# A change to a kernel

A Trainium2 kernel in Tile. Each change is traced through the code before it is run; then its result is given, and at the end why.

## The inputs

From the reference program:

~~~python
D_MODEL = 1024
BATCH = 1
SEQ = 512
DEPTH = 2
HEAD_DIM = 64
ROPE_THETA = 10000.0
NORM_EPS = 1e-6
BLOCK = 128
A_HEADS = 6
IDX_HEADS = 8
IDX_DIM = 64
TOPK_MAX = 256
B_GROUPS = ((128, 1), (512, 4), (2048, 16))
B_HEADS_PER_GROUP = 4
B_HEADS = B_HEADS_PER_GROUP * len(B_GROUPS)
C_HEADS = 8
C_KV_HEADS = 2
C_WINDOW = 128
N_BRANCHES = 3
D_FF = 4 * D_MODEL
IN_WIDTHS = (A_HEADS * HEAD_DIM, HEAD_DIM, HEAD_DIM,
             IDX_HEADS * IDX_DIM, IDX_DIM, IDX_HEADS,
             B_HEADS * HEAD_DIM, B_HEADS * HEAD_DIM, B_HEADS * HEAD_DIM,
             C_HEADS * HEAD_DIM, C_KV_HEADS * HEAD_DIM, C_KV_HEADS * HEAD_DIM,
             N_BRANCHES * D_MODEL)
IN_WIDTH = sum(IN_WIDTHS)
kernel_name = "hybrid_gated_dsa_dilated_sinkswa"
_drawn_inputs = setup_inputs
def setup_inputs(seed: int = 0) -> dict:
    key = jax.random.key(seed)
    ks = jax.random.split(key, 15)
    def normal(k, shape, scale):
        return jax.random.normal(k, shape, jnp.float32) * scale
    def gain(k, shape):
        return 1.0 + 0.05 * jax.random.normal(k, shape, jnp.float32)
    x = normal(ks[0], (BATCH, SEQ, D_MODEL), 1.0)
    positions = jnp.tile(jnp.arange(SEQ, dtype=jnp.int32)[None, :], (BATCH, 1))
    return {
        "x": x,
        "positions": positions,
        "attn_norm": gain(ks[1], (DEPTH, D_MODEL)),
        "w_in": normal(ks[2], (DEPTH, D_MODEL, IN_WIDTH), D_MODEL ** -0.5),
        "idx_k_norm": gain(ks[3], (DEPTH, IDX_DIM)),
        "sinks": normal(ks[4], (DEPTH, C_HEADS), 0.5),
        "w_a": normal(ks[5], (DEPTH, A_HEADS * HEAD_DIM, D_MODEL), (A_HEADS * HEAD_DIM) ** -0.5),
        "w_b": normal(ks[6], (DEPTH, B_HEADS_PER_GROUP * HEAD_DIM, D_MODEL), (B_HEADS_PER_GROUP * HEAD_DIM) ** -0.5),
        "w_c": normal(ks[7], (DEPTH, C_HEADS * HEAD_DIM, D_MODEL), (C_HEADS * HEAD_DIM) ** -0.5),
        "w_o": normal(ks[8], (DEPTH, D_MODEL, D_MODEL), D_MODEL ** -0.5),
        "mlp_norm": gain(ks[9], (DEPTH, D_MODEL)),
        "w_up": normal(ks[10], (DEPTH, D_MODEL, D_FF), D_MODEL ** -0.5),
        "w_down": normal(ks[11], (DEPTH, D_FF, D_MODEL), D_FF ** -0.5),
        "final_norm": gain(ks[12], (D_MODEL,)),
    }
def setup_inputs(seed=0):
    import zlib
    import numpy as np
    out = dict(_drawn_inputs(seed))
    spreads = {}
    factors = {'idx_k_norm': 3.559, 'sinks': 8.0}
    for name, (base, spread) in spreads.items():
        noise = np.random.default_rng([zlib.crc32(name.encode()), seed]).standard_normal(out[name].shape)
        drawn = base * np.exp(spread * noise) if base else spread * noise
        out[name] = __import__('jax').numpy.asarray(drawn.astype(out[name].dtype))
    for name, factor in factors.items():
        out[name] = (out[name] * factor).astype(out[name].dtype)
    return out
~~~

## The kernel

This version passes the check below.

~~~python
import math
from fractions import Fraction
from contextlib import ExitStack
from itertools import chain
import numpy as np
import concourse.bacc as _bacc
import concourse.bass as bass
import concourse.tile as tile
from concourse import mybir
from concourse._compat import with_exitstack
from concourse.bass_utils import run_bass_kernel_spmd
from concourse.masks import make_identity
F32 = mybir.dt.float32
F32R = mybir.dt.float32r
BF16 = mybir.dt.bfloat16
I32 = mybir.dt.int32
AF = mybir.ActivationFunctionType
ALU = mybir.AluOpType
P = 128
T = 512
NT = 4
D = 1024
NK = 8
HD = 64
DEPTH = 2
EPS = 1e-6
NEG = -1.0e30
TAKEN = -3.0e38
TOPK = 128
SC = 0.125
OFF_A, OFF_IQ, OFF_IK = 0, 512, 1024
OFF_BQ, OFF_BK, OFF_BV = 1096, 1864, 2632
OFF_CQ, OFF_CK = 3400, 3912
OFF_G = 4168
def f32(ap):
    return ap.bitcast(F32)
class Trunk:
    def __init__(self, ctx, tc, ins, out, dbg=None):
        self.tc, self.nc, self.ins, self.out = tc, tc.nc, ins, out
        self.dbg = dbg or {}
        pool = lambda n, **kw: ctx.enter_context(tc.tile_pool(name=n, **kw))
        self.cp = pool("cp", bufs=1)
        self.sb = pool("sb", bufs=2)
        self.ps = pool("ps", bufs=2, space=bass.MemoryType.PSUM)
        self.dr = pool("dr", bufs=1, space=bass.MemoryType.DRAM)
        self.n = 0
        self.late = []
    def uid(self, s):
        self.n += 1
        return f"{s}_{self.n}"
    BUFS = dict(a=15, raw=4, hi=5, lo=5, t=6, sg=4, pt=3, lg=3, st=24, mb=3)
    def st(self, shape, tag, dt=F32, bufs=None):
        return self.sb.tile(shape, dt, tag=tag, name=self.uid(tag), bufs=bufs or self.BUFS[tag])
    def arena(self, shape, dt=F32R):
        return self.st(shape, "a", dt)
    def psum(self, shape, tag):
        return self.ps.tile(shape, F32, tag=tag, name=self.uid("ps" + tag),
                            bufs=dict(g=3, l=2, t=2, o=1)[tag])
    def dump(self, name, ap):
        if name in self.dbg:
            self.nc.sync.dma_start(self.dbg[name], ap)
    def make_ident(self):
        self.ident = self.cp.tile([P, P], F32, name="ident")
        make_identity(self.nc, self.ident)
    def norm_consts(self):
        self.mhalf = self.cp.tile([P, 1], F32, name="mhalf")
        self.nc.gpsimd.memset(self.mhalf, -0.5)
    def masks(self):
        nc, cp = self.nc, self.cp
        w = self.st([P, 4, P], "t")
        nc.gpsimd.memset(w, 0.0)
        le, gt, ge, d16 = (w[:, i, :] for i in range(4))
        tri = lambda o, pat, cm, base: nc.gpsimd.affine_select(
            out=o, in_=o, pattern=[[pat, P]], compare_op=ALU.is_ge, fill=NEG,
            base=base, channel_multiplier=cm)
        tri(le, -1, 1, 0)
        tri(gt, 1, -1, -1)
        tri(ge, 1, -1, 0)
        it = self.st([P, P], "t", I32)
        nc.gpsimd.iota(it, pattern=[[-1, P]], base=P, channel_multiplier=1)
        nc.vector.tensor_scalar(it, it, 3, None, op0=ALU.bitwise_and)
        nc.vector.tensor_copy(d16, it)
        nc.vector.tensor_scalar(d16, d16, 0.5, NEG, op0=ALU.is_gt, op1=ALU.mult)
        tri(d16, -1, 1, 0)
        self.m_le = cp.tile([P, P], BF16, name="m_le")
        nc.vector.tensor_copy(self.m_le, le)
        self.m_c = cp.tile([P, 2, P], BF16, name="m_c")
        self.m_b0 = cp.tile([P, 2, P], BF16, name="m_b0")
        self.m_b1 = cp.tile([P, 2, P], BF16, name="m_b1")
        for m, x, y in ((self.m_c, gt, le), (self.m_b0, ge, le), (self.m_b1, le, d16)):
            nc.vector.tensor_copy(m[:, 0, :], x)
            nc.vector.tensor_copy(m[:, 1, :], y)
        sel = cp.tile([4, 2, P], F32, name="sel")
        nc.gpsimd.memset(sel, 1.0)
        for pr in range(2):
            s2 = sel[:, pr, :]
            nc.gpsimd.affine_select(out=s2, in_=s2, pattern=[[1, P]], compare_op=ALU.is_ge,
                                    fill=0.0, base=pr * P, channel_multiplier=-64)
            nc.gpsimd.affine_select(out=s2, in_=s2, pattern=[[-1, P]], compare_op=ALU.is_ge,
                                    fill=0.0, base=63 - pr * P, channel_multiplier=64)
        self.sel = cp.tile([4, 2, P], F32R, name="selr")
        nc.vector.tensor_copy(self.sel, sel)
    def load_positions(self):
        pos = self.cp.tile([P, NT], I32, name="pos")
        self.nc.sync.dma_start(pos, self.ins["positions"].rearrange("o (b p) -> p (o b)", p=P))
        return pos
    def inverse_freqs(self):
        inv = self.cp.tile([P, 32], F32, name="inv")
        vals = (10000.0 ** (-np.arange(32) / 32)).astype(np.float32)
        for i in range(32):
            self.nc.gpsimd.memset(inv[:, i : i + 1], float(vals[i]))
        return inv
    def rope_turns(self, pos, inv):
        v = self.nc.vector
        n = NT * 32
        keep = lambda dt=F32: self.arena([P, n], dt)
        posf = self.cp.tile([P, NT], F32, name="posf")
        yield v.tensor_copy(posf, pos)
        ang = keep()
        yield v.tensor_tensor(
            ang.rearrange("p (b d) -> p b d", d=32), inv.unsqueeze(1).to_broadcast([P, NT, 32]),
            posf.unsqueeze(2).to_broadcast([P, NT, 32]), op=ALU.mult)
        whole = keep(I32)
        yield v.tensor_copy(whole, ang)
        parts = self.arena([P, 4, n], I32)
        yield v.tensor_scalar(parts[:, 0, :], whole, 255, None, op0=ALU.bitwise_and)
        for j in (1, 2):
            yield v.tensor_scalar(parts[:, j, :], whole, 8 * j, 255, op0=ALU.arith_shift_right, op1=ALU.bitwise_and)
        yield v.tensor_scalar(parts[:, 3, :], whole, 24, None, op0=ALU.arith_shift_right)
        pf = self.arena([P, 4, n], F32)
        yield v.tensor_copy(pf, parts)
        wf = keep()
        yield v.tensor_copy(wf, whole)
        s1, s2 = keep(), keep()
        yield v.tensor_tensor(s2, ang, wf, op=ALU.subtract)
        yield v.tensor_scalar(s2, s2, float(np.float32(1 / (2 * math.pi))), None, op0=ALU.mult)
        inv2pi = Fraction(INV_2PI_NUM, 1 << 160)
        for j in range(4):
            c = (inv2pi * (1 << (8 * j))) % 1
            c1 = Fraction(round(c * (1 << 14)), 1 << 14)
            p = pf[:, j, :]
            if j == 0:
                yield v.tensor_scalar(s1, p, float(c1), None, op0=ALU.mult)
            else:
                yield v.scalar_tensor_tensor(s1, p, float(c1), s1, op0=ALU.mult, op1=ALU.add)
            yield v.scalar_tensor_tensor(s2, p, float(np.float32(float(c - c1))), s2, op0=ALU.mult, op1=ALU.add)
        near = keep()
        def wrap(x):
            yield v.tensor_scalar(near, x, ROUND, ROUND, op0=ALU.add, op1=ALU.subtract)
            yield v.tensor_tensor(x, x, near, op=ALU.subtract)
        yield from wrap(s1)
        yield v.tensor_tensor(s1, s1, s2, op=ALU.add)
        yield from wrap(s1)
        q = keep()
        yield v.tensor_scalar(near, s1, 0.25, None, op0=ALU.is_gt)
        yield v.scalar_tensor_tensor(q, s1, 0.25, near, op0=ALU.add, op1=ALU.subtract)
        self.turns = (s1, q)
    def rope_sines(self, s1, s2):
        nc, cp = self.nc, self.cp
        self.cos = cp.tile([P, NT, 64], F32, name="cos")
        self.sin = cp.tile([P, NT, 64], F32, name="sin")
        two_pi = float(np.nextafter(np.float32(2 * math.pi), np.float32(0)))
        s1v, s2v = (s.rearrange("p (b d) -> p b d", d=32) for s in (s1, s2))
        nc.scalar.activation(self.sin[:, :, 32:64], s1v, AF.Sin, scale=two_pi)
        nc.scalar.activation(self.sin[:, :, 0:32], s1v, AF.Sin, scale=-two_pi)
        for h in range(2):
            nc.scalar.activation(self.cos[:, :, h * 32 : h * 32 + 32], s2v, AF.Sin, scale=two_pi)
    def square_sum(self, h, half):
        nc = self.nc
        ss = self.st([P, 1], "st")
        junk = self.st([P, T], "sg")
        nc.scalar.activation(junk, h[:, half * T : half * T + T], AF.Square, accum_out=ss)
        if half == 0:
            nc.vector.tensor_scalar(ss, ss, D * EPS, None, op0=ALU.add)
        return ss
    def norm(self, h, gb, ss0=None):
        nc = self.nc
        ss0 = ss0 if ss0 is not None else self.square_sum(h, 0)
        ss1 = self.square_sum(h, 1)
        ms = self.st([P, 1], "st")
        nc.vector.tensor_scalar(ms, ss1, ss0, 1.0 / D, op0=ALU.add, op1=ALU.mult)
        rs = self.st([P, 1], "st")
        nc.gpsimd.tensor_tensor(rs, ms, self.mhalf, op=ALU.pow)
        yield
        for half in range(2):
            u = self.st([P, T], "t")
            s = slice(half * T, half * T + T)
            nc.vector.scalar_tensor_tensor(u, h[:, s], rs, gb[:, s], op0=ALU.mult, op1=ALU.mult)
            yield u
    def gain(self, ap):
        gb = self.arena([P, D], F32)
        self.nc.sync.dma_start(gb, ap.partition_broadcast(P))
        return gb
    def norm_T_steps(self, h, gb, tb, uT, ss0=None, late=False):
        nc = self.nc
        halves = self.norm(h, gb, ss0)
        next(halves)
        yield
        if late:
            halves = list(halves)
            yield
        pss = [self.transposes(u, 4) for u in halves]
        yield
        for half, ps in enumerate(pss):
            hi = uT["hi"][:, half * 4 : half * 4 + 4, tb * P : (tb + 1) * P]
            lo = uT["lo"][:, half * 4 : half * 4 + 4, tb * P : (tb + 1) * P]
            nc.scalar.copy(hi, ps)
            nc.vector.tensor_tensor(lo, ps, f32(hi), op=ALU.subtract)
        yield
    def norm_T(self, *args):
        g = self.norm_T_steps(*args, late=True)
        next(g)
        next(g)
        self.late.append(g)
    def catch_up(self):
        for g in self.late:
            run(g)
        self.late = []
    def load(self, parts, width, lo_eng=None):
        nc = self.nc
        raw = self.st([P, 1024], "raw")
        for dst, src in parts:
            nc.sync.dma_start(dst(raw), src)
        hi = self.st([P, 1024], "hi", F32R)
        lo = self.st([P, 1024], "lo", F32R)
        nc.scalar.copy(hi[:, :width], raw[:, :width])
        (lo_eng or nc.vector).tensor_tensor(lo[:, :width], raw[:, :width], f32(hi[:, :width]), op=ALU.subtract)
        return hi, lo
    def load_chunk(self, w, k0, nk, cols, pool_tiles=()):
        n = sum(c for _, c in cols)
        out = []
        for k in range(k0, k0 + nk, 2):
            parts = []
            off = 0
            for c0, c in cols:
                def dst(raw, off=off, c=c):
                    return raw[:, : 2 * n].rearrange("p (k n) -> p k n", k=2)[:, :, off : off + c]
                parts.append((dst, w[k * P : (k + 2) * P, c0 : c0 + c].rearrange("(k p) n -> p k n", p=P)))
                off += c
            hi, lo = self.load(parts, 2 * n, self.nc.gpsimd if (k - k0) // 2 in pool_tiles else None)
            for i in range(2):
                out.append((hi[:, i * n : (i + 1) * n], lo[:, i * n : (i + 1) * n]))
        return out
    def mm3(self, out, lhs, rhs, start, stop):
        nc = self.nc
        (lh, ll), (rh, rl) = lhs, rhs
        nc.tensor.matmul(out, lh, rh, start=start, stop=False)
        nc.tensor.matmul(out, lh, rl, start=False, stop=False)
        nc.tensor.matmul(out, ll, rh, start=False, stop=stop)
    def gemm_tok(self, uT, w, cols, tbs, evac, wk=None, pool_tiles=(3,)):
        n = sum(c for _, c in cols)
        wk = wk or self.load_chunk(w, 0, NK, cols, pool_tiles)
        post = None
        for tb in tbs:
            ps = self.psum([P, T], "g")
            for k in range(NK):
                lhs = tuple(uT[x][:, k, tb * P : (tb + 1) * P] for x in ("hi", "lo"))
                self.mm3(ps[:, :n], lhs, wk[k], k == 0, k == NK - 1)
            self.catch_up()
            nxt = evac(tb, ps)
            if post is not None:
                post()
            post = nxt
            yield
        if post is not None:
            post()
            yield
    def rope(self, src, tb, nh, dup=1):
        nc = self.nc
        x = src.rearrange("p (h two d) -> p h two d", two=2, d=32)
        c = self.cos[:, tb : tb + 1, :].to_broadcast([P, nh, 64])
        s = self.sin[:, tb : tb + 1, :].rearrange("p o (two d) -> p o two d", two=2).to_broadcast([P, nh, 2, 32])
        t1 = self.st([P, T], "t")
        t2 = self.st([P, T], "t")
        v1 = t1[:, : nh * 64].rearrange("p (h d) -> p h d", d=64)
        v2 = t2[:, : nh * 64].rearrange("p (h two d) -> p h two d", two=2, d=32)
        nc.vector.tensor_tensor(v1, src.rearrange("p (h d) -> p h d", d=64), c, op=ALU.mult)
        nc.vector.tensor_tensor(v2, x[:, :, ::-1, :], s, op=ALU.mult)
        v2 = t2[:, : nh * 64].rearrange("p (h d) -> p h d", d=64)
        if dup == 1:
            self.last_dve = nc.vector.tensor_tensor(v1, v1, v2, op=ALU.add)
            return t1
        o = self.st([P, T], "t")
        ov = o[:, : nh * dup * 64].rearrange("p (h e d) -> p h e d", e=dup, d=64)
        nc.vector.tensor_tensor(
            ov, v1.unsqueeze(2).to_broadcast([P, nh, dup, 64]),
            v2.unsqueeze(2).to_broadcast([P, nh, dup, 64]), op=ALU.add)
        return o
    def transposes(self, src, n):
        ps = self.psum([P, 4, P], "t")
        for i in range(n):
            self.nc.tensor.transpose(ps[:, i, :], src[:, i * P : (i + 1) * P], self.ident)
        return ps
    def stack_q(self, roped, nh):
        nc = self.nc
        q = self.arena([P, 8, P])[:, :nh, :]
        np_ = nh // 2
        ps = self.transposes(roped, np_)
        for e in range(2):
            src = ps[e * 64 : e * 64 + 64, :np_, :]
            hi = q[0:64, e::2, :]
            nc.scalar.copy(hi, src)
            nc.vector.tensor_tensor(q[64:128, e::2, :], src, f32(hi), op=ALU.subtract)
        return q
    def dup_k(self, roped, n, tb, dst):
        nc = self.nc
        ps = self.transposes(roped, n)
        for i in range(n):
            hi = dst[i][:, 0, tb * P : (tb + 1) * P]
            nc.scalar.copy(hi, ps[:, i, :])
            nc.vector.tensor_tensor(dst[i][:, 1, tb * P : (tb + 1) * P], ps[:, i, :], f32(hi), op=ALU.subtract)
    def stack_v(self, src, dst):
        nc = self.nc
        nc.scalar.copy(dst[:, 0:64], src)
        nc.vector.tensor_tensor(dst[:, 64:128], src, f32(dst[:, 0:64]), op=ALU.subtract)
    def qk(self, out, q, k, c0, n):
        nc = self.nc
        nc.tensor.matmul(out, q, k[:, 0, c0 : c0 + n], start=True, stop=False)
        nc.tensor.matmul(out, q, k[:, 1, c0 : c0 + n], start=False, stop=True)
    def softmax(self, ps_list, masks, n, init=None, sink=None, normalize=True):
        nc = self.nc
        nh = len(ps_list)
        lg = self.st([P, 1024], "lg")
        nm = self.st([P, 4], "st")
        den = self.st([P, 4], "st")
        for i, ps in enumerate(ps_list):
            li = lg[:, i * n : (i + 1) * n]
            self.last_dve = nc.vector.tensor_tensor_reduce(
                out=li, in0=ps, in1=masks[i], scale=-SC, scalar=init[i] if init else 3.0e38,
                op0=ALU.add, op1=ALU.min, accum_out=nm[:, i : i + 1])
        for i in range(nh):
            li = lg[:, i * n : (i + 1) * n]
            nc.scalar.activation(li, li, AF.Exp, bias=nm[:, i : i + 1], scale=-1.0, accum_out=den[:, i : i + 1])
        if sink is not None:
            es = self.st([P, 4], "st")
            nc.vector.tensor_tensor(es[:, :nh], sink, nm[:, :nh], op=ALU.add)
            nc.scalar.activation(es[:, :nh], es[:, :nh], AF.Exp)
            nc.vector.tensor_tensor(den[:, :nh], den[:, :nh], es[:, :nh], op=ALU.add)
        if normalize:
            rd = self.st([P, 4], "st")
            nc.vector.reciprocal(rd[:, :nh], den[:, :nh])
            for i in range(nh):
                li = lg[:, i * n : (i + 1) * n]
                if i % 2:
                    nc.scalar.mul(li, li, rd[:, i : i + 1])
                else:
                    nc.vector.tensor_scalar(li, li, rd[:, i : i + 1], None, op0=ALU.mult)
        return lg, nm, den
    def split_pt(self, ps, n):
        nc = self.nc
        pt = self.st([P, 2, T], "pt", F32R)
        nc.scalar.copy(pt[:, 0, :n], ps)
        self.last_dve = nc.vector.tensor_tensor(pt[:, 1, :n], ps, f32(pt[:, 0, :n]), op=ALU.subtract)
        return pt
    def av_shared(self, pts, vs, n):
        nc = self.nc
        ps = self.psum([P, T], "o")
        for i, (pt, v) in enumerate(zip(pts, vs)):
            nc.tensor.matmul(ps[:, :n], v, pt[:, 0, :n], start=i == 0, stop=False)
            nc.tensor.matmul(ps[:, :n], v, pt[:, 1, :n], start=False, stop=i == len(pts) - 1)
        return ps
    def put_o(self, ps, heads, qb, oT):
        nc = self.nc
        n = len(heads) * P
        t = self.st([P, T], "t")
        nc.scalar.copy(t[0:64, :n], ps[64:128, :n])
        for i, hd in enumerate(heads):
            o = oT(hd // 2)[(hd % 2) * 64 : (hd % 2) * 64 + 64, qb * P : (qb + 1) * P]
            nc.vector.tensor_tensor(o, ps[0:64, i * P : (i + 1) * P], t[0:64, i * P : (i + 1) * P], op=ALU.add)
    def idx_project(self, uT, w, wk=None):
        self.iq = {}
        def ev(tb, ps):
            r = self.rope(ps, tb, 8)
            def post():
                self.iq[tb] = self.stack_q(r, 8)
            return post
        yield from self.gemm_tok(uT, w, [(OFF_IQ, 512)], range(1, NT), ev, wk)
    def small_project(self, uT, w, l):
        nc = self.nc
        self.ikd = self.arena([P, 2, T])
        self.ckd = [self.arena([P, 2, T]) for _ in range(2)]
        self.cv = self.arena([P, NT, 2, P])
        self.iw = {}
        def ev(tb, ps):
            sq = self.st([P, 64], "st64", bufs=4)
            ss = self.st([P, 1], "st")
            nc.scalar.activation(sq, ps[:, 0:64], AF.Square, accum_out=ss)
            ms = self.st([P, 1], "st")
            nc.vector.tensor_scalar(ms, ss, 1.0 / HD, EPS, op0=ALU.mult, op1=ALU.add)
            rs = self.st([P, 1], "st")
            nc.gpsimd.tensor_tensor(rs, ms, self.mhalf, op=ALU.pow)
            ikn = self.st([P, 64], "st64", bufs=4)
            nc.vector.scalar_tensor_tensor(ikn, ps[:, 0:64], rs, self.ikg[l], op0=ALU.mult, op1=ALU.mult)
            iw = self.st([P, 8], "iw", bufs=8)
            nc.vector.tensor_scalar(iw, ps[:, 64:72], float(np.float32(8 ** -0.5)), None, op0=ALU.mult)
            self.iw[tb] = iw
            ck = self.rope(ps[:, 72:200], tb, 2, dup=2)
            for g in range(2):
                self.stack_v(ps[:, 200 + 64 * g : 264 + 64 * g], self.cv[:, tb, g, :])
            ik = self.rope(ikn, tb, 1, dup=2)
            def post():
                self.dup_k(ck, 2, tb, self.ckd)
                self.dup_k(ik, 1, tb, [self.ikd])
            return post
        yield from self.gemm_tok(uT, w, [(OFF_IK, 72), (OFF_CK, 256)], (1, 2, 3, 0), ev)
    def idx_score(self):
        nc = self.nc
        self.score = {}
        a2, a1 = self.arena([P, D], F32), self.arena([P, D], F32)
        accs = {3: a2[:, 0:T], 2: a1[:, 0:T], 1: a2[:, T:D]}
        for qb in (3, 2, 1):
            n = (qb + 1) * P
            acc = accs[qb]
            for h in range(8):
                ps = self.psum([P, T], "l")
                self.qk(ps[:, :n], self.iq[qb][:, h, :], self.ikd, 0, n)
                rel = self.st([P, T], "t")
                nc.scalar.activation(rel[:, :n], ps[:, :n], AF.Relu, scale=SC)
                wcol = self.iw[qb][:, h : h + 1]
                if h == 0:
                    nc.vector.tensor_scalar(acc[:, :n], rel[:, :n], wcol, None, op0=ALU.mult)
                else:
                    nc.vector.scalar_tensor_tensor(acc[:, :n], rel[:, :n], wcol, acc[:, :n], op0=ALU.mult, op1=ALU.add)
                yield
            dg = acc[:, qb * P : n]
            nc.vector.tensor_tensor(dg, dg, self.m_le, op=ALU.add)
            self.score[qb] = acc
            self.dump(f"score{qb}", acc)
            yield
    def topk(self):
        nc = self.nc
        self.mask_a = {0: self.m_le}
        for qb in (1, 2, 3):
            n = (qb + 1) * P
            acc = self.score[qb]
            for r in range(TOPK // 8):
                m8 = self.st([P, 8], "m8", bufs=4)
                with self.tc.issue_after(self.last_dve.ins):
                    nc.vector.max(out=m8, in_=acc[:, :n])
                    nc.vector.match_replace(out=acc[:, :n], in_to_replace=m8, in_values=acc[:, :n], imm_value=TAKEN)
                yield
            mb = self.st([P, T], "mb", BF16)
            nc.vector.tensor_scalar(mb[:, :n], acc[:, :n], -2.0e38, NEG, op0=ALU.is_gt, op1=ALU.mult)
            self.mask_a[qb] = mb
            yield
    def a_project(self, uT, w):
        self.aq = {}
        self.akd = self.arena([P, 2, T])
        self.av = self.arena([P, NT, P])
        def ev(tb, ps):
            self.stack_v(ps[:, 448:512], self.av[:, tb, :])
            r = self.rope(ps[:, :448], tb, 7)
            k2 = self.st([P, T], "t")
            self.nc.vector.tensor_copy(
                k2[:, :P].rearrange("p (e d) -> p e d", e=2),
                r[:, 384:448].unsqueeze(1).to_broadcast([P, 2, 64]))
            def post():
                self.dup_k(k2, 1, tb, [self.akd])
                self.aq[tb] = self.stack_q(r, 6)
            return post
        yield from self.gemm_tok(uT, w, [(OFF_A, 512)], range(NT), ev)
    def a_attend(self):
        nc = self.nc
        self.oA = [self.arena([P, 2, T], F32), self.arena([P, 2, T], F32)]
        oT = lambda p: self.oA[p // 2][:, p % 2, :]
        def unit(qb, h0):
            n = (qb + 1) * P
            lgs, pts = [], []
            def logits():
                for hs in ((h0, h0 + 1), (h0 + 2,)):
                    pss = []
                    for h in hs:
                        ps = self.psum([P, T], "l")
                        self.qk(ps[:, :n], self.aq[qb][:, h, :], self.akd, 0, n)
                        pss.append(ps[:, :n])
                    lg, _, _ = self.softmax(pss, [self.mask_a[qb][:, :n]] * len(hs), n)
                    lgs.extend(lg[:, i * n : (i + 1) * n] for i in range(len(hs)))
            def transpose():
                for sb in range(qb + 1):
                    ps = self.psum([P, 4, P], "t")
                    for i in range(3):
                        nc.tensor.transpose(ps[:, i, :], lgs[i][:, sb * P : (sb + 1) * P], self.ident)
                    pts.append(self.split_pt(ps.rearrange("p h q -> p (h q)")[:, : 3 * P], 3 * P))
            def values():
                ps = self.av_shared(pts, [self.av[:, sb, :] for sb in range(qb + 1)], 3 * P)
                self.put_o(ps, [h0, h0 + 1, h0 + 2], qb, oT)
            return logits, transpose, values
        yield from pipeline([unit(qb, h0) for qb in range(NT) for h0 in (0, 3)])
    def c_project(self, uT, w):
        self.cq = {}
        def ev(tb, ps):
            r = self.rope(ps, tb, 8)
            def post():
                self.cq[tb] = self.stack_q(r, 8)
            return post
        yield from self.gemm_tok(uT, w, [(OFF_CQ, 512)], range(NT), ev)
    def c_attend(self, l):
        nc = self.nc
        nc.gpsimd.tensor_scalar(self.nsink[l], self.sink[l], -1.0, None, op0=ALU.mult)
        self.oC = [self.arena([P, 2, T], F32), self.arena([P, 2, T], F32)]
        oT = lambda p: self.oC[p // 2][:, p % 2, :]
        def unit(qb, g):
            b0 = max(qb - 1, 0)
            nb = qb - b0 + 1
            n = nb * P
            mask = self.m_c.rearrange("p b c -> p (b c)")[:, 2 * P - n :]
            lgs, pts = [], []
            def logits():
                pss = []
                for i in range(4):
                    if i % 2 == 0:
                        ps = self.psum([P, T], "l")
                    o = ps[:, (i % 2) * 256 : (i % 2) * 256 + n]
                    self.qk(o, self.cq[qb][:, 4 * g + i, :], self.ckd[g], b0 * P, n)
                    pss.append(o)
                lg, _, _ = self.softmax(
                    pss, [mask] * 4, n,
                    init=[self.nsink[l][:, 4 * g + i : 4 * g + i + 1] for i in range(4)],
                    sink=self.sink[l][:, 4 * g : 4 * g + 4])
                lgs.append(lg)
            def transpose():
                for sb in range(nb):
                    ps = self.psum([P, 4, P], "t")
                    for i in range(4):
                        nc.tensor.transpose(ps[:, i, :], lgs[0][:, i * n + sb * P : i * n + (sb + 1) * P], self.ident)
                    pts.append(self.split_pt(ps.rearrange("p h q -> p (h q)"), T))
            def values():
                ps = self.av_shared(pts, [self.cv[:, b0 + sb, g, :] for sb in range(nb)], T)
                self.put_o(ps, [4 * g + i for i in range(4)], qb, oT)
            return logits, transpose, values
        yield from pipeline([unit(qb, g) for qb in range(NT) for g in range(2)])
    def b_alloc(self):
        self.stat_n = self.st([P, 2, NT, 4], "bst", bufs=6)
        self.stat_c = self.st([P, 2, NT, 4], "bst", bufs=6)
    def b_project(self, uT, w, pr):
        nc = self.nc
        res = {}
        for which, off in (("v", OFF_BV), ("q", OFF_BQ), ("k", OFF_BK)):
            cols = [(off + g * 256 + pr * P, P) for g in range(3)]
            if which != "v":
                dst = [self.arena([P, 2, T]) for _ in range(3)]
                res[which] = dst
                def ev(tb, ps, dst=dst):
                    r = self.rope(ps[:, :384], tb, 6)
                    def post():
                        pt = self.transposes(r, 3)
                        s = slice(tb * P, (tb + 1) * P)
                        nc.scalar.copy(dst[0][:, 0, s], pt[:, 0, :])
                        nc.vector.tensor_tensor(dst[0][:, 1, s], pt[:, 0, :], f32(dst[0][:, 0, s]), op=ALU.subtract)
                        for g in (1, 2):
                            src = pt[:, g, :].rearrange("p (j r) -> p r j", r=4)
                            hi, lo = (dst[g][:, x, :].rearrange("p (r j) -> p r j", r=4)[:, :, tb * 32 : tb * 32 + 32]
                                      for x in (0, 1))
                            nc.scalar.copy(hi, src)
                            nc.vector.tensor_tensor(lo, src, f32(hi), op=ALU.subtract)
                    return post
            else:
                v0 = self.arena([P, 2, NT, P])
                raw = self.arena([P, NT, 256], F32)
                res["v0"] = v0
                def ev(tb, ps, v0=v0, raw=raw):
                    nc.scalar.copy(v0[:, 0, tb, :], ps[:, 0:P])
                    nc.vector.tensor_tensor(v0[:, 1, tb, :], ps[:, 0:P], f32(v0[:, 0, tb, :]), op=ALU.subtract)
                    t = self.st([P, T], "t")
                    nc.scalar.copy(t[:, :256], ps[:, P:384])
                    nc.sync.dma_start(raw[tb * 32 : tb * 32 + 32, :, :], t[:, :256])
            yield from self.gemm_tok(uT, w, cols, range(NT), ev)
            if which == "v":
                vh = self.arena([P, NT, 256])
                vl = self.arena([P, NT, 256])
                nc.scalar.copy(vh, raw)
                nc.vector.tensor_tensor(vl, raw, f32(vh), op=ALU.subtract)
                res["v1"] = (vh, vl)
        self.b[pr] = res
    def b_attend(self, pr):
        nc = self.nc
        r = self.b[pr]
        ob = self.arena([P, 2, T], F32)
        o0, o1 = ob[:, 0, :], ob[:, 1, :]
        self.ob[pr] = (o0, o1)
        def unit(e, kind, b2, po):
            j = 2 * pr + e
            ep = slice(e * 64, e * 64 + 64)
            q = lambda g, s: tuple(r["q"][g][ep, x, s] for x in (0, 1))
            k = lambda g, s: tuple(r["k"][g][ep, x, s] for x in (0, 1))
            st = self.stat_n if kind == 0 else self.stat_c
            bs = (2 * b2, 2 * b2 + 1)
            nbs = [min(b, 1) + 1 if kind == 0 else 2 for b in bs]
            blocks = [(i, x) for i in range(2) for x in range(nbs[i])]
            tiles = {}
            def logits():
                pss, masks = [], []
                ps = self.psum([P, T], "l")
                for i, b in enumerate(bs):
                    s = slice(b * P, (b + 1) * P)
                    n = nbs[i] * P
                    o = ps[:, i * 256 : i * 256 + n]
                    if kind == 0:
                        self.mm3(o, q(0, s), k(0, slice((b + 1) * P - n, (b + 1) * P)), True, True)
                    else:
                        for g in (1, 2):
                            self.mm3(o[:, (g - 1) * P : g * P], q(g, s), k(g, s), True, True)
                    m = self.m_b0 if kind == 0 else self.m_b1
                    pss.append(o)
                    masks.append(m.rearrange("p b c -> p (b c)")[:, 256 - n :])
                lg = tiles["lg"] = self.st([P, 1024], "lg")
                for i, b in enumerate(bs):
                    self.last_dve = nc.vector.tensor_tensor_reduce(
                        out=lg[:, i * 256 : i * 256 + nbs[i] * P], in0=pss[i], in1=masks[i], scale=-SC,
                        scalar=3.0e38, op0=ALU.add, op1=ALU.min, accum_out=st[:, 0, b, j : j + 1])
                for i, b in enumerate(bs):
                    li = lg[:, i * 256 : i * 256 + nbs[i] * P]
                    nc.scalar.activation(li, li, AF.Exp, bias=st[:, 0, b, j : j + 1], scale=-1.0,
                                         accum_out=st[:, 1, b, j : j + 1])
            def transpose():
                pt = self.psum([P, 4, P], "t")
                for c, (i, x) in enumerate(blocks):
                    a = i * 256 + x * P
                    nc.tensor.transpose(pt[:, c, :], tiles["lg"][:, a : a + P], self.ident)
                n = len(blocks) * P
                tiles["pt"] = self.split_pt(pt.rearrange("p h q -> p (h q)")[:, :n], n)
            def values():
                if b2 == 0:
                    po.append(self.psum([P, T], "o"))
                for c, (i, x) in enumerate(blocks):
                    b = bs[i]
                    if kind == 0:
                        v = tuple(r["v0"][:, y, b - nbs[i] + 1 + x, e * 64 : e * 64 + 64] for y in (0, 1))
                    else:
                        v = tuple(vv[:, b, x * P + e * 64 : x * P + e * 64 + 64] for vv in r["v1"])
                    rhs = tuple(tiles["pt"][:, y, c * P : (c + 1) * P] for y in (0, 1))
                    self.mm3(po[0][0:64, b * P : (b + 1) * P], v, rhs, x == 0, x == nbs[i] - 1)
                if b2 == 1:
                    nc.scalar.copy((o0, o1)[kind][ep, :], po[0][0:64, :])
            return logits, transpose, values
        units = []
        for e in range(2):
            for kind in range(2):
                po = []
                units += [unit(e, kind, b2, po) for b2 in range(2)]
        yield from pipeline(units)
    def b_merge(self):
        nc = self.nc
        v = nc.vector
        cn = self.st([P, 2, NT, 4], "bst", bufs=6)
        for b in range(NT):
            src = self.stat_c[b * 32 : b * 32 + 32, :, :, :].rearrange("p s r j -> p r s j")
            t = self.st([32, NT, 2, 4], "bt", bufs=4)
            v.tensor_copy(t, src)
            nc.sync.dma_start(cn[:, :, b, :], t)
        nm0, d0 = self.stat_n[:, 0], self.stat_n[:, 1]
        nm1, d1 = cn[:, 0], cn[:, 1]
        s16 = lambda: self.st([P, NT, 4], "s16", bufs=12)
        nM = s16()
        v.tensor_tensor(nM, nm0, nm1, op=ALU.min)
        es = []
        for nm in (nm0, nm1):
            e = s16()
            v.tensor_tensor(e, nM, nm, op=ALU.subtract)
            nc.scalar.activation(e, e, AF.Exp)
            es.append(e)
        a, b_ = s16(), s16()
        v.tensor_tensor(a, es[0], d0, op=ALU.mult)
        v.tensor_tensor(b_, es[1], d1, op=ALU.mult)
        v.tensor_tensor(a, a, b_, op=ALU.add)
        rd = s16()
        v.reciprocal(rd, a)
        rows = []
        for e in es:
            v.tensor_tensor(e, e, rd, op=ALU.mult)
        yield
        for e in es:
            ps = self.psum([P, 4, P], "t")
            for b in range(NT):
                nc.tensor.transpose(ps[0:4, b, :], e[:, b, :], self.ident)
            w = self.st([P, 2, T], "pt", F32R)[0:4]
            pf = ps.rearrange("p b q -> p (b q)")[0:4, :]
            nc.scalar.copy(w[:, 0, :], pf)
            v.tensor_tensor(w[:, 1, :], pf, f32(w[:, 0, :]), op=ALU.subtract)
            rows.append(w)
        yield
        self.oB = self.arena([P, 2, T], F32)
        for pr in range(2):
            o0, o1 = self.ob[pr]
            bc = []
            for w in rows:
                ps = self.psum([P, T], "l")
                nc.tensor.matmul(ps, self.sel[:, pr, :], w[:, 0, :], start=True, stop=False)
                nc.tensor.matmul(ps, self.sel[:, pr, :], w[:, 1, :], start=False, stop=True)
                bc.append(ps)
            t = self.st([P, T], "t")
            v.tensor_tensor(t, o0, bc[0], op=ALU.mult)
            t2 = self.st([P, T], "t")
            v.tensor_tensor(t2.rearrange("p (j r) -> p j r", r=4),
                            bc[1].rearrange("p (j r) -> p j r", r=4),
                            o1.rearrange("p (r j) -> p j r", r=4), op=ALU.mult)
            v.tensor_tensor(self.oB[:, pr, :], t, t2, op=ALU.add)
            yield
    def split_o(self):
        nc = self.nc
        self.dump("oA0", self.oA[0]); self.dump("oA1", self.oA[1])
        self.dump("oB", self.oB)
        self.dump("oC0", self.oC[0]); self.dump("oC1", self.oC[1])
        out = []
        for t, n in ((self.oA[0], 2), (self.oA[1], 1), (self.oB, 2), (self.oC[0], 2), (self.oC[1], 2)):
            for i in range(n):
                s = self.arena([P, 2, T])
                nc.scalar.copy(s[:, 0, :], t[:, i, :])
                nc.vector.tensor_tensor(s[:, 1, :], t[:, i, :], f32(s[:, 0, :]), op=ALU.subtract)
                out.append((s[:, 0, :], s[:, 1, :]))
        self.os = (out[0:3], out[3:5], out[5:9])
    def gates(self, uT, w, f, sgs):
        nc = self.nc
        wk = self.load_chunk(w, 0, NK, [(OFF_G + i * D + f * P, P) for i in range(3)], (0, 1, 2, 3))
        for i in range(3):
            ps = self.psum([P, T], "g")
            for k in range(NK):
                lhs = tuple(x[:, i * P : (i + 1) * P] for x in wk[k])
                self.mm3(ps, lhs, (uT["hi"][:, k, :], uT["lo"][:, k, :]), k == 0, k == NK - 1)
                if k == 3:
                    yield
            sg = self.st([P, T], "sg")
            nc.scalar.activation(sg, ps, AF.Tanh, scale=0.5)
            d = self.dr.tile([P, T], F32, name=self.uid("sgd"))
            nc.sync.dma_start(d, sg)
            sgs.append(d)
            yield
    def branches(self, l, f, sgs):
        nc = self.nc
        ins = self.ins
        wa, wb, wc = ins["w_a"][l], ins["w_b"][l], ins["w_c"][l]
        fs = slice(f * P, (f + 1) * P)
        kk = lambda w: w[:, fs].rearrange("(k p) n -> p k n", p=P)
        v3 = lambda raw, a, n: raw[:, a * P : (a + n) * P].rearrange("p (k n) -> p k n", n=P)
        h1 = self.load([(lambda r: v3(r, 0, 3), kk(wa)), (lambda r: v3(r, 3, 2), kk(wb))], 5 * P)
        h2 = self.load([(lambda r: v3(r, 0, 4), kk(wc))], 4 * P)
        sgd, sgs = sgs, []
        for d in sgd:
            t = self.st([P, T], "sg")
            nc.sync.dma_start(t, d)
            sgs.append(t)
        for i, (ws, a, os_) in enumerate(((h1, 0, self.os[0]), (h1, 3, self.os[1]), (h2, 0, self.os[2]))):
            ps = self.psum([P, T], "g")
            for k, o in enumerate(os_):
                lhs = tuple(x[:, (a + k) * P : (a + k + 1) * P] for x in ws)
                self.mm3(ps, lhs, o, k == 0, k == len(os_) - 1)
            nc.vector.scalar_tensor_tensor(sgs[i], sgs[i], 1.0, ps, op0=ALU.add, op1=ALU.mult)
            if i:
                nc.vector.tensor_tensor(sgs[0], sgs[0], sgs[i], op=ALU.add)
        m = self.arena([P, 2, T])
        nc.scalar.activation(m[:, 0, :], sgs[0], AF.Copy, scale=0.5)
        nc.vector.scalar_tensor_tensor(m[:, 1, :], sgs[0], 0.5, f32(m[:, 0, :]), op0=ALU.mult, op1=ALU.subtract)
        self.m.append((m[:, 0, :], m[:, 1, :]))
        yield
    def out_project(self, l, done):
        nc = self.nc
        ss = {}
        for c in range(2):
            wk = self.load_chunk(self.ins["w_o"][l], 0, NK, [(c * T, T)])
            for tb in range(NT):
                s = slice(tb * P, (tb + 1) * P)
                ps = self.psum([P, T], "g")
                for k in range(NK):
                    self.mm3(ps, tuple(x[:, s] for x in self.m[k]), wk[k], k == 0, k == NK - 1)
                self.catch_up()
                hc = self.h[tb][:, c * T : (c + 1) * T]
                nc.vector.tensor_tensor(hc, hc, ps, op=ALU.add)
                if c == 0:
                    ss[tb] = self.square_sum(self.h[tb], 0)
                else:
                    done(tb, ss[tb])
                yield
    def mlp(self, l, uT, done):
        nc = self.nc
        acts, ss = {}, {}
        def finish(i, ps):
            r = self.st([P, T], "t")
            nc.scalar.activation(r, ps, AF.Relu)
            nc.scalar.activation(r, r, AF.Square)
            a = self.arena([P, 2, T])
            nc.scalar.copy(a[:, 0, :], r)
            nc.vector.tensor_tensor(a[:, 1, :], r, f32(a[:, 0, :]), op=ALU.subtract)
            acts[i] = (a[:, 0, :], a[:, 1, :])
        def up_part(wk, i, ps, s):
            for k in range(NK):
                lhs = tuple(x[:, i * P : (i + 1) * P] for x in wk[k])
                self.mm3(ps[:, s], lhs, (uT["hi"][:, k, s], uT["lo"][:, k, s]), k == 0, k == NK - 1)
        def up(c):
            wk = self.load_chunk(self.ins["w_up"][l], 0, NK, [(c * T, T)])
            if c == 0:
                pss = [self.psum([P, T], t) for t in ("g", "g", "l", "l")]
                for half in range(2):
                    for i, ps in enumerate(pss):
                        up_part(wk, i, ps, slice(half * 256, half * 256 + 256))
                        if half:
                            finish(i, ps)
                        elif i == 1:
                            self.catch_up()
                        yield
                return
            for i in range(4):
                ps = self.psum([P, T], "g")
                up_part(wk, i, ps, slice(0, T))
                finish(c * 4 + i, ps)
                yield
        def down(qd):
            for c in range(2):
                wk = self.load_chunk(self.ins["w_down"][l], qd * NK, NK, [(c * T, T)])
                for tb in (1, 2, 3, 0):
                    s = slice(tb * P, (tb + 1) * P)
                    ps = self.psum([P, T], "g")
                    for k in range(NK):
                        self.mm3(ps, tuple(x[:, s] for x in acts[qd * NK + k]), wk[k], k == 0, k == NK - 1)
                    self.catch_up()
                    hc = self.h[tb][:, c * T : (c + 1) * T]
                    nc.vector.tensor_tensor(hc, hc, ps, op=ALU.add)
                    if qd == 3:
                        if c == 0:
                            ss[tb] = self.square_sum(self.h[tb], 0)
                        else:
                            done(tb, ss[tb])
                    yield
        for qd in range(4):
            yield from up(2 * qd)
            yield from up(2 * qd + 1)
            yield from down(qd)
    def new_uT(self):
        return {x: self.sb.tile([P, NK, T], F32R, tag="uT" + x, name=self.uid("uT"), bufs=1) for x in ("hi", "lo")}
    def params(self):
        nc, cp = self.nc, self.cp
        self.ikg, self.sink, self.nsink = [], [], []
        for l in range(DEPTH):
            g = cp.tile([P, 64], F32, name=f"ikg{l}")
            nc.sync.dma_start(g, self.ins["idx_k_norm"][l].partition_broadcast(P))
            s = cp.tile([P, 8], F32, name=f"sink{l}")
            nc.sync.dma_start(s, self.ins["sinks"][l].partition_broadcast(P))
            ns = cp.tile([P, 8], F32, name=f"nsink{l}")
            self.ikg.append(g)
            self.sink.append(s)
            self.nsink.append(ns)
def run(gen):
    for _ in gen:
        pass
def pipeline(units):
    depth = len(units[0])
    for r in range(len(units) + depth - 1):
        for s in reversed(range(depth)):
            if 0 <= r - s < len(units):
                units[r - s][s]()
        yield
def draw(gen, n):
    for _ in range(n):
        next(gen, None)
def merge(*streams):
    order = sorted(((i + 0.5) / n, j) for j, (_, n) in enumerate(streams) for i in range(n))
    for _, j in order:
        next(streams[j][0], None)
def build(tr):
    nc, ins = tr.nc, tr.ins
    x = ins["x"]
    uT = tr.new_uT()
    order = (1, 2, 3, 0)
    hs = {tb: tr.arena([P, D], F32) for tb in order}
    cols = [(OFF_IQ, 512)]
    ET = mybir.EngineType
    with tr.tc.manual_schedule(engines={ET.SP, ET.Activation, ET.DVE}):
        inv = tr.inverse_freqs()
        nc.sync.dma_start(hs[1], x[0, P : 2 * P, :])
        pos = tr.load_positions()
        gb = tr.gain(ins["attn_norm"][0])
        tr.make_ident()
        tr.norm_consts()
        turns = tr.rope_turns(pos, inv)
        steps = {tb: tr.norm_T_steps(hs[tb], gb, tb, uT) for tb in order}
        def angle(n):
            for _ in range(n):
                next(turns, None)
        load = lambda k, pool=(): tr.load_chunk(ins["w_in"][0], k, 2, cols, pool)
        xload = lambda tb: nc.sync.dma_start(hs[tb], x[0, tb * P : tb * P + P, :])
        angle(8)
        next(steps[1])
        angle(2)
        next(steps[1])
        wk = load(0)
        xload(2)
        next(steps[1])
        angle(2)
        next(steps[2])
        wk += load(2)
        angle(4)
        next(steps[2])
        wk += load(4, (0,))
        xload(3)
        next(steps[2])
        angle(2)
        next(steps[3])
        angle(8)
        wk += load(6)
        xload(0)
        next(steps[3])
        next(steps[3])
        next(steps[0])
        run(turns)
        tr.rope_sines(*tr.turns)
        next(steps[0])
        next(steps[0])
        tr.params()
    hd = [x[0, tb * P : (tb + 1) * P, :] for tb in range(NT)]
    for l in range(DEPTH):
        w = ins["w_in"][l]
        tr.b, tr.ob, tr.m = {}, {}, []
        tr.b_alloc()
        sgs = [[] for _ in range(NK)]
        gt = chain(*[tr.gates(uT, w, f, sgs[f]) for f in range(NK)])
        run(tr.idx_project(uT, w, wk if l == 0 else None))
        sp, cp = tr.small_project(uT, w, l), tr.c_project(uT, w)
        draw(sp, NT)
        if l == 0:
            tr.masks()
        draw(cp, 1)
        run(sp)
        merge((tr.idx_score(), 28), (cp, 5))
        tk = tr.topk()
        ca = tr.c_attend(l)
        draw(ca, 1)
        draw(gt, 1)
        merge((ca, 10), (gt, 11))
        merge((tr.b_project(uT, w, 0), 16), (tk, 14))
        ba, bp = tr.b_attend(0), tr.b_project(uT, w, 1)
        merge((ba, 10), (gt, 12), (tk, 12))
        draw(bp, 1)
        run(ba)
        merge((bp, 15), (tk, 14))
        ba, ap = tr.b_attend(1), tr.a_project(uT, w)
        merge((ba, 10), (gt, 12), (tk, 12))
        draw(ap, 1)
        run(ba)
        run(tk)
        merge((ap, 5), (tr.b_merge(), 5))
        merge((tr.a_attend(), 11), (gt, 12))
        run(gt)
        tr.split_o()
        for f in range(NK):
            run(tr.branches(l, f, sgs[f]))
        gb = tr.gain(ins["mlp_norm"][l])
        uT = tr.new_uT()
        tr.h = []
        for tb in range(NT):
            h = tr.arena([P, D], F32)
            nc.sync.dma_start(h, hd[tb])
            tr.h.append(h)
        run(tr.out_project(l, lambda tb, ss: tr.norm_T(tr.h[tb], gb, tb, uT, ss)))
        if l + 1 < DEPTH:
            gb2 = tr.gain(ins["attn_norm"][l + 1])
            uT2 = tr.new_uT()
            hd = [tr.dr.tile([P, D], F32, name=f"h_{l}_{tb}") for tb in range(NT)]
            def done(tb, ss):
                tr.norm_T(tr.h[tb], gb2, tb, uT2, ss)
                nc.sync.dma_start(hd[tb], tr.h[tb])
        else:
            gb2 = tr.gain(ins["final_norm"])
            uT2 = None
            def done(tb, ss):
                halves = tr.norm(tr.h[tb], gb2, ss)
                next(halves)
                for half, u in enumerate(halves):
                    nc.sync.dma_start(tr.out[0, tb * P : (tb + 1) * P, half * T : half * T + T], u)
        run(tr.mlp(l, uT, done))
        uT = uT2
ROUND = 1.5 * 2.0 ** 23
INV_2PI_NUM = 232605209918111709774537830547806037080859518310
@with_exitstack
def tile_trunk(ctx: ExitStack, tc: tile.TileContext, *args, dbg=None):
    ins = dict(zip(_INS, args[:-1]))
    build(Trunk(ctx, tc, ins, args[-1], dbg))
_INS = ["x", "positions", "attn_norm", "w_in", "idx_k_norm", "sinks", "w_a", "w_b", "w_c", "w_o",
        "mlp_norm", "w_up", "w_down", "final_norm"]
_OUT = (1, T, D)
def kernel(**inputs):
    nc = _bacc.Bacc("TRN2", target_bir_lowering=False, num_devices=1)
    arrays, args = {}, []
    for name in _INS:
        a = np.ascontiguousarray(inputs[name])
        arrays[f"in_{name}_dram"] = a
        args.append(nc.dram_tensor(f"in_{name}_dram", a.shape, mybir.dt.from_np(a.dtype), kind="ExternalInput").ap())
    out = nc.dram_tensor("out_0_dram", _OUT, F32, kind="ExternalOutput").ap()
    with tile.TileContext(nc) as tc:
        tile_trunk(tc, *args, out)
    if not nc.is_finalized():
        nc.finalize()
    r = run_bass_kernel_spmd(nc, [arrays], core_ids=[0])
    return r.results[0]["out_0_dram"]
~~~

## The check

Each version is built for the chip and then run in the instruction-level simulator with its race detector on. The run must end, and the outputs must be finite and agree with the reference within bounds. A version can fail by a data race, a semaphore race, a deadlock, NaN or inf, wrong values, a read of memory that it has not written, or a refusal by the build. The simulator fills memory that was never written with NaN and refuses most reads of bytes that still belong to an earlier tile. Tile gives a tile its slot at its first write; tiles of one tag take their slots in the order in which the code first writes them, while other ready work may be reordered; a deadlock over slots is found when the kernel is built. The race detector takes semaphore waits and drains, with what follows from them, as order. Queue order serves between TensorE's matmuls and transposes, except in the row-tile case below; on another engine it does not order a compute instruction's write after an earlier compute instruction's read, whatever the distance. It also counts as data races, when nothing orders them, two engines on one PSUM bank and 32-partition quadrant, reads included; two matmuls from different row tiles of one tiling mode into one bank and quadrant; and two Pool instructions in which different Q7 cores both read or both write the same 16 partitions, the cores being counted from each operand's start partition. A wait on an engine's compute instruction covers its earlier compute instructions. Most reads of SBUF or PSUM bytes last written under another tensor's name are refused, padding included.

## Change 1, to the kernel above

~~~diff
--- before.py
+++ after.py
@@ -493,7 +493,7 @@
             def post():
                 self.cq[tb] = self.stack_q(r, 8)
             return post
-        yield from self.gemm_tok(uT, w, [(OFF_CQ, 512)], range(NT), ev)
+        yield from self.gemm_tok(uT, w, [(OFF_CQ, 512)], range(NT), ev, None, ())
     def c_attend(self, l):
         nc = self.nc
         nc.gpsimd.tensor_scalar(self.nsink[l], self.sink[l], -1.0, None, op0=ALU.mult)
@@ -924,10 +924,10 @@
         ca = tr.c_attend(l)
         draw(ca, 1)
         draw(gt, 1)
-        merge((ca, 10), (gt, 11))
+        merge((ca, 10), (gt, 17))
         merge((tr.b_project(uT, w, 0), 16), (tk, 14))
         ba, bp = tr.b_attend(0), tr.b_project(uT, w, 1)
-        merge((ba, 10), (gt, 12), (tk, 12))
+        merge((ba, 10), (gt, 6), (tk, 12))
         draw(bp, 1)
         run(ba)
         merge((bp, 15), (tk, 14))
~~~

### Trace

1. Hunk 1: `c_project` passes `None, ()` for `wk` and `pool_tiles`, so the `lo` subtraction of its fourth weight pair leaves Pool. It touches tags "raw", "hi" and "lo". Hunk 2: the merge with `c_attend` draws 17 gate steps, not 11. Hunk 3: the merge with `b_attend(0)` draws 6, not 12. The two move gate work that uses PSUM tag "g" and tags "sg", "raw", "hi", "lo", plus DRAM tiles `sgd`. No shape or buffer count changes.

2. Binding of the new arguments. `gemm_tok(self, uT, w, cols, tbs, evac, wk=None, pool_tiles=(3,))` receives `None` and `()`. `wk = wk or self.load_chunk(w, 0, NK, cols, pool_tiles)` therefore loads. For k = 0, 2, 4, 6 the test `(k - k0) // 2 in pool_tiles` is false, `lo_eng` is None, and `(lo_eng or nc.vector)` picks the Vector engine. All four pairs now take the path that pairs 0 to 2 took.

3. Legality of the fourth subtraction. Its operands are `raw[:, :1024]` and `f32(hi[:, :1024])`, both SBUF from partition 0, output `lo` in F32R. The two SBUF inputs start in the same quadrant, so the Trainium skill's hang between Vector instructions (two SBUF inputs in different quadrants) does not arise. The value is one fp32 subtraction, same as for pairs 0 to 2.

4. Can the moved subtraction block the Vector queue for ever? "lo" has 5 slots. `draw(sp, NT)` has already written all four token blocks' matmuls of `small_project`, so its four chunk tiles have no reader left unwritten. When `draw(cp, 1)` loads, pair 0 may use the fifth slot, and pairs 1 to 3 wait for those matmuls. Their PSUM "g" evacuations come earlier in code than the load, and depend on nothing in `c_project`. Pairs 1 and 2 already wait on Vector for the same releases; pair 3 adds a fourth wait of the same sort with no edge back. In layer 0, `masks()` sits between; its Vector work depends only on Pool and on tag "t", not on "lo". No cycle.

5. Gate step count. Per f, `gates` yields at `k == 3` and after `sgs.append(d)`, for three i: 6 steps. Eight f give 48. Draws are now 1 + 17 + 6 + 12 + 12 = 48, formerly 1 + 11 + 12 + 12 + 12 = 48. `run(gt)` ends the chain before `branches` reads `sgs[f]`, so each list holds three DRAM tiles.

6. Is a gate left half done when another chunk is loaded? That would hold 4 of 5 "hi" slots while a projection needs 4 more, with the gate's remaining matmuls written later: a deadlock. After hunk 2 the count is 18 = 3·6. Step 18 is the yield after i = 2 of f = 2, so all its weight reads are written before `b_project(0)` loads. After hunk 3 it is 24 = 4·6, before `draw(bp, 1)`. The next merge reaches 36 before `draw(ap, 1)`, and the last reaches 48. The question closes at every boundary.

7. Is anything drawing weights inside those merges? `c_attend` and `b_attend` call no `load`. `cp` has five yields, drawn 1 + 5, so it is exhausted before `draw(gt, 1)`. `c_attend` yields 8 + 3 − 1 = 10 and is drawn 11 times; `b_attend(0)` likewise yields 10 and then meets `run(ba)`.

8. PSUM in the denser merge. In code order a gate holds one "g" tile across one yield; `c_attend` uses "l", "t", "o". Tags hold 3 + 2 + 2 + 1 = 8 banks, all disjoint, so no bank is shared with a softmax read. A "g" slot is freed by `nc.scalar.activation(sg, ps, AF.Tanh, scale=0.5)`, whose "sg" slot is freed by `dma_start(d, sg)`; neither waits on attention. Middle trip, gt step 9: f = 1, i = 1, as ordinary as before.

9. The third merge: six gate draws fall at (i+0.5)/6, twelve top-k draws at (i+0.5)/12. `issue_after(self.last_dve.ins)` names a Vector instruction already traced; gates never set `last_dve`, so those edges are unchanged and point backward. Top-k totals 52 draws for 51 yields, untouched. Gates take no arena tile, so tag "a" keeps its order.

10. Forecast: a pass. The riskiest new access is the fourth `lo` write on Vector, closed by `draw(sp, NT)` having written every reader of the older tiles. The moved gates are closed by 18 and 24 both being multiples of six.

Verdict before the run: it passes the check (chance of passing: 94 in 100).

### Result

The version passed the check.

## Why change 1 passed

A near version deadlocked:

~~~text
DeadlockException: Deadlock detected!
Tile hi_409_1836 (needed by I-1838, InstTensorCopy from kernel.py::226) is waiting for a slot of tag 'hi' of pool 'sb' (bufs=5); all of that tag's slots are held by hi_391_1781, hi_394_1789, hi_397_1797, hi_400_1805, hi_406_1828.
Tile raw_437_2003 (needed by I-2004, InstDMACopy from kernel.py::223) is waiting for a slot of tag 'raw' of pool 'sb' (bufs=4); all of that tag's slots are held by raw_408_1832, raw_411_1840, raw_414_1848, raw_434_1995.
Tile psg_426_1955 (needed by I-1956, InstMatmult from kernel.py::247) is waiting for a slot of tag 'g' of pool 'ps' (bufs=3); all of that tag's slots are held by psg_417_1856, psg_420_1889, psg_423_1922.
[cut]
~~~

From that version to this one:

~~~diff
--- before.py
+++ after.py
@@ -494,5 +494,5 @@
                 self.cq[tb] = self.stack_q(r, 8)
             return post
-        yield from self.gemm_tok(uT, w, [(OFF_CQ, 512)], range(NT), ev)
+        yield from self.gemm_tok(uT, w, [(OFF_CQ, 512)], range(NT), ev, None, ())
     def c_attend(self, l):
         nc = self.nc
@@ -924,9 +924,9 @@
         ca = tr.c_attend(l)
         draw(ca, 1)
-        draw(gt, 2)
-        merge((ca, 10), (gt, 11))
+        draw(gt, 1)
+        merge((ca, 10), (gt, 17))
         merge((tr.b_project(uT, w, 0), 16), (tk, 14))
         ba, bp = tr.b_attend(0), tr.b_project(uT, w, 1)
-        merge((ba, 10), (gt, 12), (tk, 12))
+        merge((ba, 10), (gt, 6), (tk, 12))
         draw(bp, 1)
         run(ba)
~~~

The easiest place to break was the boundary between the gate stream and the next `b_project`. One `gates` call yields six times (two per `i`, three `i`), and its four "hi" tiles are read until the last `i`. `draw(gt, 1)` with `merge((ca, 10), (gt, 17))` makes 18 = 3·6, so no gate is half done when `b_project(0)` loads; `(gt, 6)` then gives 24 before `draw(bp, 1)`.

The near version drew 2 + 11 = 13, one step into f = 2, stopping at `if k == 3: yield`. Its message shows that state: hi_391, hi_394, hi_397 and hi_400 (likely that gate's weights) plus hi_406 (likely `b_project`'s first pair) hold all 5 slots, and hi_409 waits. The gate's i = 1 and 2 matmuls would free the four, but their "g" tiles come later in code than psg_417, psg_420, psg_423 and psg_426. The first three hold every "g" slot and likely await weights from hi_409, which closes the circle.

The rule, from the stated Tile behaviour and the message, is that tiles of one tag are first written in code order. The `c_project` edit is likely not needed: its loads come before the first gate step.

On a chip. No chip run of this version is shown, and a pass in the simulator leaves that open.

The trace in hindsight. Step 6 decided it: it named the 4-of-5 "hi" hold and found 18, 24, 36 and 48 all multiples of six. Recounted, those hold, as do step 5's total 48, step 7's 10 yields and step 9's 51 yields for 52 draws. Two small counts are false. Step 1 says "Hunk 3", but the diff has two hunks; both `merge` edits stand in the second. Step 4 calls pair 3's wait a fourth, but by its own account pair 0 may use the fifth slot and pairs 1 and 2 wait, so it is the third. Step 6 stated the danger without the "g" order that completes the circle; the near run supplies it. The result settles the build doubts of steps 4 and 8. No second fault was named.

To carry over. When draws from an interleaved generator are rebalanced, sum them at each point where another stream loads through the same pool tag, and check that the generator stands at the end of a unit, with no later reader of its held slots.
